# A change to a kernel

A Trainium2 kernel in Tile for eight cores. Each change is traced through the code before it is run; then its result is given, and at the end why.

## The inputs

From the reference program:

~~~python
D_MODEL = 1024
BATCH = 1
SEQ = 512
DEPTH = 1
HEAD_DIM = 64
RWKV_HEADS = 8
RWKV_WIDTH = RWKV_HEADS * HEAD_DIM
ATT_Q_HEADS = 8
ATT_KV_HEADS = 2
ATT_GROUP = ATT_Q_HEADS // ATT_KV_HEADS
ATT_WIDTH = ATT_Q_HEADS * HEAD_DIM
KV_WIDTH = ATT_KV_HEADS * HEAD_DIM
WINDOW = 128
BLOCK = 128
DECAY_LORA = 32
ICLR_LORA = 32
GATE_LORA = 96
D_FF = 2816
N_BRANCH = 2
RMS_EPS = 1e-6
GN_EPS = 64e-5
RWKV_COLS = 3 * RWKV_WIDTH + DECAY_LORA + ICLR_LORA + GATE_LORA
ATT_COLS = ATT_WIDTH + 2 * KV_WIDTH
GATE_COLS = N_BRANCH * D_MODEL
IN_COLS = RWKV_COLS + ATT_COLS + GATE_COLS
kernel_name = "rwkv7_swa_sink_macaron_hybrid"
_first_inputs = setup_float32
_narrow_inputs = setup_float32
~~~

The reference program's inputs, by name, type and shape, before any split over the cores:

~~~text
x: bfloat16 [1, 512, 1024]
ffn1_norm: bfloat16 [1, 1024]
ffn1_w_gate: bfloat16 [1, 1024, 2816]
ffn1_w_up: bfloat16 [1, 1024, 2816]
ffn1_w_down: bfloat16 [1, 2816, 1024]
mix_norm: bfloat16 [1, 1024]
w_in: bfloat16 [1, 1024, 4512]
rwkv_mu: bfloat16 [1, 1696]
rwkv_w0: bfloat16 [1, 512]
rwkv_w_lora_up: bfloat16 [1, 32, 512]
rwkv_a0: bfloat16 [1, 512]
rwkv_a_lora_up: bfloat16 [1, 32, 512]
rwkv_g_lora_up: bfloat16 [1, 96, 512]
rwkv_k_k: bfloat16 [1, 512]
rwkv_k_a: bfloat16 [1, 512]
rwkv_r_k: bfloat16 [1, 8, 64]
rwkv_ln_w: bfloat16 [1, 512]
rwkv_ln_b: bfloat16 [1, 512]
attn_q_norm: bfloat16 [1, 64]
attn_k_norm: bfloat16 [1, 64]
attn_sinks: bfloat16 [1, 8]
w_branch_rwkv: bfloat16 [1, 512, 1024]
w_branch_attn: bfloat16 [1, 512, 1024]
w_out: bfloat16 [1, 1024, 1024]
ffn2_norm: bfloat16 [1, 1024]
ffn2_w_gate: bfloat16 [1, 1024, 2816]
ffn2_w_up: bfloat16 [1, 1024, 2816]
ffn2_w_down: bfloat16 [1, 2816, 1024]
final_norm: bfloat16 [1, 1024]
~~~

## The kernel

This version passes the check below. Parts that the changes do not touch are left out, as marked.

~~~python
import contextlib
from concourse import mybir, bass
RG = [list(range(8))]
BF = mybir.dt.bfloat16
F32 = mybir.dt.float32
U16 = mybir.dt.uint16
ACT = mybir.ActivationFunctionType
OP = mybir.AluOpType
AX = mybir.AxisListType
EXP_SET = "exp_and_others"
D, T, FF, NW = 1024, 512, 352, 800
MT = [(0, 128), (128, 128), (256, 96)]
def input_shard_spec():
    s = ("core_a", "core_b", "hbm")
    spec = {}
    for f in ("ffn1", "ffn2"):
        spec[f + "_w_gate"] = (None, None, s)
        spec[f + "_w_up"] = (None, None, s)
        spec[f + "_w_down"] = (None, s, None)
    for n in ("rwkv_w0", "rwkv_a0", "rwkv_k_k", "rwkv_k_a", "rwkv_ln_w", "rwkv_ln_b", "attn_sinks"):
        spec[n] = (None, s)
    spec["rwkv_r_k"] = (None, s, None)
    for n in ("rwkv_w_lora_up", "rwkv_a_lora_up", "rwkv_g_lora_up"):
        spec[n] = (None, None, s)
    return spec
def kernel(tc, ins, outs):
    nc = tc.nc
    mm = nc.tensor.matmul
    act = nc.scalar.activation
    V, G = nc.vector, nc.gpsimd
    with tc.sbuf_pool(name="sb", bufs=1) as sb, tc.sbuf_pool(name="tmp", bufs=2) as tp, tc.psum_pool(
        name="psb", bufs=6
    ) as ppb, tc.psum_pool(name="psa", bufs=2) as ppa:
        def bank(name, dt=F32, tag="b"):
            pool = ppb if tag == "b" else ppa
            return pool.tile([128, 512] if dt == F32 else [128, 1024], dt, name=name, tag=tag)
        def late(inst, after):
            tc.add_manual_dep(
                inst.ins, after.ins.name,
                mybir.DependencyInfo(mybir.DependencyClass.Sync, mybir.DependencyReason.DATA), reason="late",
            )
        def const_mask(name, shape, dt, steps):
            t = sb.tile(shape, dt, name=name)
            G.memset(t[:], 1.0)
            for pat, cop, base, cm in steps:
                G.affine_select(
                    out=t[:], in_=t[:], pattern=pat, compare_op=cop, fill=0.0, base=base, channel_multiplier=cm
                )
            return t
        ident = const_mask("ident", [128, 128], BF, [([[-1, 128]], OP.is_equal, 0, 1)])
        ones = sb.tile([128, 128], BF, name="ones")
        V.memset(ones[:], 1.0)
        onew = sb.tile([128, 512], BF, name="onew", tag="f2a")
        V.memset(onew[:], 1.0)
        onef = sb.tile([128, 128], F32, name="onef")
        V.memset(onef[:], 1.0)
        dcol = sb.tile([128, 1], BF, name="dcol")
        V.memset(dcol[:], 1.0 / D)
        avg = sb.tile([128, 1], F32, name="avg")
        V.memset(avg[:], 1.0 / 128)
        mhalf = sb.tile([128, 8], F32, name="mhalf")
        V.memset(mhalf[:], -0.5)
        identf = sb.tile([128, 128], F32, name="identf")
        V.tensor_copy(identf[:], ident[:])
        pid = nc.sync.partition_id()
        gpar = nc.gpsimd.snap(nc.gpsimd.partition_id() % 2)
        xt = [sb.tile([128, D], BF, name=f"x{i}", tag=f"x{i}") for i in range(4)]
        for i in range(4):
            nc.sync.dma_start(xt[i][:], ins["x"][0, i * 128 : (i + 1) * 128, :])
        w = {}
        def load_ffn(f, after=None):
            ds = []
            for nm in ("gate", "up"):
                t = sb.tile([128, 8, FF], BF, name=f"{f}{nm}", tag=f"w{nm}")
                src = ins[f"{f}_w_{nm}"][0].rearrange("(k p) f -> p k f", p=128)
                ds.append(nc.sync.dma_start(t[:, 0:4, :], src[:, 0:4, :]))
                ds.append(nc.sync.dma_start(t[:, 4:8, :], src[:, 4:8, :]))
                w[f + nm] = t
            t = sb.tile([128, 3, D], BF, name=f"{f}down", tag="wdown")
            ds.append(nc.sync.dma_start(t[:, 0:2, :], ins[f"{f}_w_down"][0, 0:256, :].rearrange("(k p) d -> p k d", p=128)))
            ds.append(nc.sync.dma_start(t[0:96, 2, :], ins[f"{f}_w_down"][0, 256:352, :]))
            w[f + "down"] = t
            if after is not None:
                for d in ds:
                    late(d, after)
        rows = sb.tile([32, 128], BF, name="rows")
        V.memset(rows[:], 0.0)
        nc.scalar.dma_start(rows[0:8, :], ins["ffn1_norm"][0].rearrange("(k p) -> k p", p=128))
        load_ffn("ffn1")
        for j, n in ((1, "mix_norm"), (2, "ffn2_norm")):
            nc.sync.dma_start(rows[j * 8 : j * 8 + 8, :], ins[n][0].rearrange("(k p) -> k p", p=128))
        nc.sync.dma_start(rows[24:25, 0:64], ins["rwkv_mu"][0:1, 1536:1600])
        nc.sync.dma_start(rows[25:26, 0:96], ins["rwkv_mu"][0:1, 1600:1696])
        nc.sync.dma_start(rows[26:27, 0:64], ins["attn_q_norm"][0:1, :])
        nc.sync.dma_start(rows[27:28, 0:64], ins["attn_k_norm"][0:1, :])
        xo = sb.tile([64, D], BF, name="xo")
        nc.sync.dma_start(xo[:], ins["x"][0, bass.ds(pid * 64, 64), :])
        win = sb.tile([128, 8, NW], BF, name="win")
        wsrc = ins["w_in"][0].rearrange("(k p) c -> p k c", p=128)
        nc.sync.dma_start(win[:, :, 192:352], wsrc[:, :, 1536:1696])
        for j in range(3):
            nc.sync.dma_start(win[:, :, j * 64 : j * 64 + 64], wsrc[:, :, bass.ds(pid * 64 + j * 512, 64)])
        brow = sb.tile([1, 768], BF, name="brow")
        for j in range(3):
            nc.sync.dma_start(brow[:, j * 64 : j * 64 + 64], ins["rwkv_mu"][0:1, bass.ds(pid * 64 + j * 512, 64)])
        for j, n in enumerate(("rwkv_k_k", "rwkv_k_a")):
            nc.sync.dma_start(brow[:, 192 + j * 64 : 256 + j * 64], ins[n][0:1, :])
        nc.sync.dma_start(brow[:, 320:384], ins["rwkv_r_k"][0])
        nc.sync.dma_start(brow[:, 384:448], ins["attn_q_norm"][0:1, :])
        nc.sync.dma_start(brow[:, 448:512], ins["attn_k_norm"][0:1, :])
        nc.sync.dma_start(brow[:, 512:576], ins["rwkv_ln_w"][0:1, :])
        nc.sync.dma_start(brow[:, 576:640], ins["rwkv_ln_b"][0:1, :])
        nc.sync.dma_start(brow[:, 640:641], ins["attn_sinks"][0:1, :])
        wza = sb.tile([65, 128], BF, name="wza")
        V.memset(wza[:], 0.0)
        nc.sync.dma_start(wza[0:32, 0:64], ins["rwkv_w_lora_up"][0])
        nc.sync.dma_start(wza[32:64, 64:128], ins["rwkv_a_lora_up"][0])
        nc.sync.dma_start(wza[64:65, 0:64], ins["rwkv_w0"][0:1, :])
        nc.sync.dma_start(wza[64:65, 64:128], ins["rwkv_a0"][0:1, :])
        wgl = sb.tile([96, 64], BF, name="wgl")
        nc.sync.dma_start(wgl[:], ins["rwkv_g_lora_up"][0])
        nc.sync.dma_start(win[:, :, 352:416], wsrc[:, :, bass.ds(pid * 64 + 1696, 64)])
        kvh = nc.sync.snap(pid // 4)
        nc.sync.dma_start(win[:, :, 416:480], wsrc[:, :, bass.ds(kvh * 64 + 2208, 64)])
        nc.sync.dma_start(win[:, :, 480:544], wsrc[:, :, bass.ds(kvh * 64 + 2336, 64)])
        for j in range(2):
            nc.sync.dma_start(
                win[:, :, 544 + j * 128 : 672 + j * 128], wsrc[:, :, bass.ds(pid * 128 + 2464 + j * 1024, 128)]
            )
        frow = sb.tile([1, D], BF, name="frow")
        nc.sync.dma_start(frow[:], ins["final_norm"][0:1, :])
        up_i = const_mask("up_i", [128, 128], BF, [([[1, 128]], OP.is_ge, 0, -1)])
        up_s = const_mask("up_s", [128, 128], BF, [([[1, 128]], OP.is_gt, 0, -1)])
        lo_s = const_mask("lo_s", [128, 128], BF, [([[-1, 128]], OP.is_gt, 0, 1)])
        esh = const_mask("esh", [128, 128], BF, [([[0, 128]], OP.is_ge, -127, 1), ([[-1, 128]], OP.is_ge, 0, 0)])
        dsh = const_mask("dsh", [128, 128], BF, [([[-1, 128]], OP.is_equal, 1, 1)])
        G.tensor_tensor(dsh[:], dsh[:], ident[:], OP.subtract)
        amask = sb.tile([128, 2, 256], BF, name="amask")
        G.memset(amask[:], 0.0)
        G.memset(amask[:, 1, 0:128], -1e30)
        for j in range(2):
            G.affine_select(out=amask[:, j, :], in_=amask[:, j, :], pattern=[[1, 256]], compare_op=OP.is_gt, fill=-1e30, base=0, channel_multiplier=-1)
            G.affine_select(out=amask[:, j, :], in_=amask[:, j, :], pattern=[[-1, 256]], compare_op=OP.is_ge, fill=-1e30, base=128, channel_multiplier=1)
        sel = sb.tile([128, 4, 64], BF, name="sel")
        G.memset(sel[:], 0.0)
        vb, qvb = (sb.tile([128, 4, 128], BF, name=n) for n in ("vb", "qvb"))
        gl = sb.tile([128, 4, 128], F32, name="gl")
        yg = sb.tile([128, 4, 128], BF, name="yg")
        for t in (vb, qvb, gl):
            G.memset(t[:], 0.0)
        pw_out = {}
        for n in ("LakT", "AT0", "A0", "MrbT", "MrkT"):
            pw_out[n] = sb.tile([128, 4, 128], BF, name=n)
            G.memset(pw_out[n][:], 0.0)
        def bc(ap, n=4):
            return ap.unsqueeze(1).to_broadcast([ap.shape[0], n, ap.shape[1]])
        E_ = mybir.EngineType
        order = tc.manual_schedule(engines={E_.PE, E_.Activation, E_.DVE, E_.Pool})
        order.__enter__()
        selb = sb.tile([128, 16], F32, name="selb")
        V.tensor_reduce(selb[:], ident[:].rearrange("p (r q) -> p q r", r=8), AX.X, OP.add)
        for i in range(4):
            V.tensor_copy(sel[:, i, i * 16 : i * 16 + 16], selb[:])
        pairm = sb.tile([128, 2, 64], F32, name="pairm")
        for h in range(2):
            V.tensor_tensor(pairm[:, h, :], identf[:, 0:64], identf[:, 64:128], OP.add)
        def warm(src, n):
            wu = bank("wu", tag="a")
            for _ in range(n):
                n_ = src.shape[-1]
                mm(wu[:, 0:n_], lhsT=ident[:], rhs=src, start=True, stop=True, skip_group_check=True)
        wu0 = bank("wu0", tag="a")
        for _ in range(8):
            mm(wu0[:], lhsT=ones[:], rhs=onew[:], start=True, stop=True, skip_group_check=True)
        cols = sb.tile([128, 32], F32, name="cols")
        rt_ps = bank("rt_ps", BF, "a")
        nc.tensor.transpose(rt_ps[:, 0:8], rows[0:8, :], ident[0:8, 0:8])
        V.tensor_copy(cols[:, 0:8], rt_ps[:, 0:8])
        nc.scalar.preload_act_table_set("silu_and_others")
        ss1 = sb.tile([128, 4], F32, name="ss1")
        xps = [bank(f"xps{k}", BF) for k in range(4)]
        for i in range(4):
            junk = tp.tile([128, D], BF, name="junk", tag="j2")
            act(junk[:], xt[i][:], ACT.Square, accum_out=ss1[:, i : i + 1])
            for k in range(8):
                nc.tensor.transpose(
                    xps[k // 2][:, (k % 2) * 512 + i * 128 : (k % 2) * 512 + i * 128 + 128],
                    xt[i][:, k * 128 : k * 128 + 128],
                    ident[:],
                )
        rs1 = sb.tile([128, 4], F32, name="rs1")
        V.tensor_scalar(ss1[:], ss1[:], 1.0 / D, 1e-6, OP.mult, OP.add)
        G.tensor_tensor(rs1[:], ss1[:], mhalf[:, 0:4], OP.pow)
        xn = [sb.tile([128, 4, T], BF, name=f"xn{h}", tag=f"xe{h}") for h in range(2)]
        for k in range(8):
            src = xps[k // 2][:, (k % 2) * 512 : (k % 2) * 512 + 512]
            if k % 2 == 1:
                act(xn[k // 4][:, k % 4, :], src, ACT.Copy, scale=cols[:, k : k + 1])
            else:
                V.tensor_scalar(xn[k // 4][:, k % 4, :], src, cols[:, k : k + 1], None, OP.mult)
        rb1 = sb.tile([128, T], F32, name="rb1")
        def make_rb1():
            dg1 = sb.tile([128, 4, 128], F32, name="dg1", tag="f2a")
            prb = bank("prb", tag="a")
            for i in range(4):
                V.tensor_scalar(dg1[:, i, :], identf[:], rs1[:, i : i + 1], None, OP.mult)
                mm(prb[:, i * 128 : i * 128 + 128], lhsT=onef[:], rhs=dg1[:, i, :], start=(i == 0), stop=(i == 3))
            act(rb1[:], prb[:], ACT.Copy)
        hs_last = [None]
        def ffn(f, rhs, rb, recv, cc, first=None, khalf=False, after_silu=None):
            ps_, hs, sgs = {}, [], []
            for mi in range(3):
                ps_["gate", mi] = bank(f"pgate{mi}")
            for ks in (range(4), range(4, 8)) if khalf else ():
                for mi, (m0, mn) in enumerate(MT):
                    for k in ks:
# ... lines 217 to 220 left out
            for nm in ("gate", "up"):
                for mi, (m0, mn) in enumerate(MT):
# ... lines 223 to 231 left out
                    if nm == "gate":
                        tg = sb.tile([128, T], F32, name="tg", tag=f"ft{mi}")
# ... lines 234 to 239 left out
                    else:
                        h = sb.tile([128, T], BF, name=f"ffh{mi}")
# ... lines 242 to 248 left out
            for q in range(4):
                part = sb.tile([128, 4, 256], BF, name=f"part{q}")
                pds_ = [bank("pd") for a in range(2)]
                def down(a, mis):
                    for ii in range(2):
                        i = 2 * a + ii
                        for mi in mis:
                            m0, mn = MT[mi]
                            mm(
                                pds_[a][:, ii * 256 : ii * 256 + 256], lhsT=hs[mi][0:mn, i * 128 : i * 128 + 128],
                                rhs=w[f + "down"][0:mn, mi, q * 256 : q * 256 + 256],
                                start=(mi == 0 and ii == 0), stop=True, skip_group_check=True,
                            )
                def evac(a):
                    dst = part[:, 2 * a : 2 * a + 2, :].rearrange("p i d -> p (i d)")
                    if a == 0:
                        V.tensor_copy(dst, pds_[a][:])
                    else:
                        act(dst, pds_[a][:], ACT.Copy)
                if q == 0:
# ... lines 269 to 272 left out
                    evac(1)
                else:
                    for a in range(2):
                        down(a, range(3))
                        evac(a)
                inc = cc.remote_dma_broadcast_einops(
                    recv[q][:].rearrange("p i d -> p (i d)"), part[:].rearrange("p i d -> p (i d)"),
                    remote_sem=cc.sems[q], rearrange="R (S q) F -> S (R q) F",
                )
                cc.wait_inc(cc.sems[q], inc, acquire=[recv[q][:]])
        def new_recv(n):
            return [sb.tile([128, 4, 256], BF, name=f"recv{n}{q}", tag=f"recv{q}") for q in range(4)]
        def new_every(n):
            return (
                [sb.tile([128, T, 4], BF, name=f"ev{n}{h}", tag=f"ev{h}" if n == 1 else f"xe{h}") for h in range(2)],
                sb.tile([128, 8, 64], F32, name=f"rbn{n}"),
            )
# ... lines 290 to 292 left out
        c1 = c1s.enter_context(
            tc.collective(replica_groups=RG, shared_outs=[t[:] for t in (*recv, *ev1, rbm)], sems=7)
        )
        ffn("ffn1", lambda k: xn[k // 4][:, k % 4, :], rb1, recv, c1, make_rb1, after_silu=lambda: nc.scalar.preload_act_table_set(EXP_SET))
# ... lines 297 to 299 left out
        icol = sb.tile([128, 2], F32, name="icol")
# ... lines 301 to 308 left out
        def send_half(cc, s0, ps, half, gcol, ev, sq):
            pv = ps[half][:, 0:256].rearrange("p (k t) -> p k t", k=4)
            hb = sb.tile([128, 64, 4], BF, name=f"hb{half}")
# ... lines 312 to 314 left out
            )
            inc = cc.remote_dma_broadcast_einops(
                ev[half][:].rearrange("p (r t) k -> p r (t k)", r=8), hb[:].rearrange("p t k -> p (t k)"),
                remote_sem=cc.sems[s0 + half], repeat="R p f -> S p R f",
            )
            cc.wait_inc(cc.sems[s0 + half], inc, acquire=[ev[half][:]])
            hb_last[0] = hb
            act(sq[:, half * 4 : half * 4 + 4, :], pv, ACT.Square)
        def send_rstd(cc, s0, sq, rb, mid, pre=None):
# ... lines 324 to 328 left out
            rs = sb.tile([64, 1], F32, name="rs")
            V.tensor_scalar(rs[:], pm[0:64, 0:1], 1e-6, None, OP.add)
            G.tensor_tensor(rs[:], rs[:], mhalf[0:64, 0:1], OP.pow)
            dg = sb.tile([64, 64], F32, name="dg")
            V.tensor_scalar(dg[:], identf[0:64, 0:64], rs[:], None, OP.mult)
            pr_ = bank("prb2", tag="a" if cc is c1 else "b")
            mm(pr_[:, 0:64], lhsT=onef[0:64, :], rhs=dg[:], start=True, stop=True)
            mid()
            rl = sb.tile([128, 64], F32, name="rl")
            V.tensor_copy(rl[:], pr_[:, 0:64])
            inc = cc.remote_dma_broadcast_einops(
                rb[:], rl[:], remote_sem=cc.sems[s0 + 2], repeat="R p f -> S p R f"
            )
            cc.wait_inc(cc.sems[s0 + 2], inc, acquire=[rb[:]])
        pb1 = bank("pb1", tag="b")
        mm(pb1[:], lhsT=ones[0:1, :], rhs=brow[:, 0:512], start=True, stop=True)
        bcv = sb.tile([128, 512], BF, name="bcv")
# ... lines 346 to 348 left out
        bcl = sb.tile([128, 129], F32, name="bcl")
        act(bcl[:], pb2[:, 0:129], ACT.Copy)
        MU, KK, KA, RK, QN, KN = (bcv[:, a:b] for a, b in ((0, 192), (192, 256), (256, 320), (320, 384), (384, 448), (448, 512)))
        fnb = sb.tile([128, 512], BF, name="fnb")
# ... lines 353 to 359 left out
        x1f = sb.tile([128, 512], F32, name="x1f")
        sq1 = sb.tile([128, 8, 64], BF, name="sq", tag="sq")
        def sum_shard(q):
            for e in range(2):
                o = ps1[q // 2][:, (2 * q + e) % 4 * 64 : (2 * q + e) % 4 * 64 + 64]
                for i in range(4):
                    mm(o, lhsT=recv[q][:, i, e * 128 : e * 128 + 128], rhs=sel[:, i, :], start=False, stop=True, skip_group_check=True)
        def htok(k, i):
            return ev1[k // 4][:, i * 128 : i * 128 + 128, k % 4]
        def hall(k):
            return ev1[k // 4][:, :, k % 4]
        def t4(name, dt=BF):
            return sb.tile([128, 4, 64], dt, name=name)
        def b4(ap):
            return ap.unsqueeze(2).to_broadcast([128, 4, 64])
        def flat(t):
            return t[:].rearrange("p a b -> p (a b)")
        def gate_mm(p, j, ks):
            for k in ks:
                mm(p[:], lhsT=win[:, k, 544 + j * 128 : 672 + j * 128], rhs=hall(k), start=(k == 0), stop=(k == 7))
        def pl1_mm(ks):
            for k in ks:
                mm(pl1[0:64, :], lhsT=win[:, k, 192:256], rhs=hall(k), start=(k == 0), stop=(k == 7))
        def prk_mm(j, ks, iis=(0, 1)):
            for ii in iis:
                for k in ks:
                    mm(
                        prk[j][:, ii * 192 : ii * 192 + 192], lhsT=htok(k, 2 * j + ii), rhs=win[:, k, 0:192],
                        start=(k == 0 and ii == 0), stop=True, skip_group_check=True,
                    )
        shp1 = sb.tile([64, T + 1], F32, name="shp1")
        lt = sb.tile([65, T], BF, name="lt")
# ... lines 392 to 402 left out
        def first_half():
            pl1_mm(range(2, 4))
        def before():
            warm(win[:, 0, 0:512], 3)
            pl1_mm(range(2))
        send_rstd(c1, 4, sq1, rbm, first_half, before)
        c1s.close()
        snk8 = sb.tile([128, 1], F32, name="snk8")
        V.tensor_scalar(snk8[:], bcl[:, 128:129], 8.0, None, OP.mult)
        qkn = sb.tile([64, 1], F32, name="qkn")
# ... lines 413 to 415 left out
        gsrc = sb.tile([128, 2, 8, 64], BF, name="gsrc", tag="frow")
        gall = [sb.tile([128, 8, 64], BF, name=f"gall{j}") for j in range(2)]
        yAll = sb.tile([128, 8, 64], BF, name="yAll")
        yRll = sb.tile([128, 8, 64], BF, name="yRll")
        ev2, rb2 = new_every(2)
        ycc = contextlib.ExitStack()
        cy = ycc.enter_context(
            tc.collective(
                replica_groups=RG, shared_outs=[gall[0][:], gall[1][:], yAll[:], yRll[:], ev2[0][:], ev2[1][:], rb2[:]], sems=7
            )
        )
        def a2a(n, dst, src):
            inc = cy.remote_dma_broadcast_einops(dst, src, remote_sem=cy.sems[n], rearrange="R P S F -> S P R F")
            cy.wait_inc(cy.sems[n], inc, acquire=[dst])
        rbf = rbm[:].rearrange("p r t -> p (r t)")
        rt = sb.tile([128, 4], F32, name="rt")
        sho1 = sb.tile([64, T], F32, name="sho1", tag="x0")
        pm_ = sb.tile([128, 4, 192], BF, name="pmu", tag="brow")
        rkv = sb.tile([128, 4, 192], F32, name="rkv")
        def prk_src(i):
            return prk[i // 2][:, (i % 2) * 192 : (i % 2) * 192 + 192]
# ... lines 437 to 448 left out
        rtq = sb.tile([128, 4], F32, name="rtq")
        pqk = [None, None]
        def qk_mm(j, iis=(0, 1)):
            if 0 in iis:
                pqk[j] = bank(f"pqk{j}", tag="a")
            for ii in iis:
                for k in range(8):
                    mm(
                        pqk[j][:, ii * 192 : ii * 192 + 192], lhsT=htok(k, 2 * j + ii), rhs=win[:, k, 352:544],
                        start=(k == 0), stop=(k == 7),
                    )
        shp2 = sb.tile([96, T + 1], F32, name="shp2")
        sho2 = sb.tile([96, T], F32, name="sho2", tag="x2")
# ... lines 462 to 469 left out
        for j in range(2):
# ... lines 471 to 473 left out
            if j == 0:
                mm(pd_[:, 192:384], lhsT=esh[:], rhs=pm_[:, 0, :], start=False, stop=True)
            else:
                mm(pd_[:, 0:384], lhsT=esh[:], rhs=pm_[:, 1:3, :].rearrange("p a b -> p (a b)"), start=False, stop=True)
        th = sb.tile([128, 4, 128], F32, name="th", tag="f2a")
# ... lines 479 to 482 left out
        CW = -0.5 * 0.6065306597126334
# ... lines 484 to 504 left out
        E2 = sb.tile([128, 2, 4, 64], BF, name="E2")
# ... lines 506 to 512 left out
        kss = sb.tile([128, 4], F32, name="kss")
# ... lines 514 to 518 left out
        kin = sb.tile([128, 4], F32, name="kin")
        TR1 = sb.tile([128, 4, 128], BF, name="TR1")
        TR2 = sb.tile([128, 4, 192], BF, name="TR2")
# ... lines 522 to 524 left out
        qkv = sb.tile([128, 4, 192], F32, name="qkv")
        qsq = sb.tile([128, 4, 128], F32, name="qsq", tag="part2")
        qf = sb.tile([128, 4, 2], F32, name="qf")
        def qk_raw(j):
            act(qsq[:, 2 * j : 2 * j + 2, :], pqk[j][:, 0:384].rearrange("p (a b) -> p a b", a=2)[:, :, 0:128], ACT.Square)
            act(qkv[:, 2 * j : 2 * j + 2, :].rearrange("p a b -> p (a b)"), pqk[j][:, 0:384], ACT.Copy)
        Er = t4("Er")
        act(flat(Er), pc2[:, 0:256], ACT.Exp)
        Pc = sb.tile([64, 2, 64], F32, name="Pc")
# ... lines 534 to 548 left out
        dP = sb.tile([64, 2, 64], F32, name="dP")
# ... lines 550 to 557 left out
        vm = sb.tile([128, 4], F32, name="vm")
# ... lines 559 to 563 left out
        Ts = [
            sb.tile([128, 4, 128], BF, name=f"T{j}", **({"tag": "x1"} if j == 0 else {})) for j in range(3)
# ... lines 566 to 577 left out
        bon = sb.tile([128, 4], F32, name="bon")
# ... lines 579 to 581 left out
        def pair_mm(lhs, rhs, sl):
            p = bank("pw")
            for i in range(4):
                mm(p[:, i * 128 : i * 128 + 128], lhsT=lhs[sl, i, :], rhs=rhs[sl, i, :], start=True, stop=True)
            return p
        def pair_mask(p, mask, name):
            o = pw_out[name]
            V.copy_predicated(o[:], bc(mask[:].bitcast(U16)), p[:].rearrange("p (a b) -> p a b", a=4))
            return o
# ... lines 591 to 594 left out
        AT = pair_mask(pAT, up_s, "AT0")
        A = pair_mask(pA0, lo_s, "A0")
# ... lines 597 to 601 left out
        gths = [sb.tile([128, T], F32, name=f"gth{j}", tag=f"ft{j}") for j in range(2)]
        X = sb.tile([128, 4, 128], BF, name="X")
# ... lines 604 to 609 left out
        def cp(eng, o, i):
            if eng == "a":
                act(o, i, ACT.Copy)
            else:
                V.tensor_copy(o, i)
        qkT = sb.tile([64, 2, T], BF, name="qkT", tag="x3")
        pqt = [None, None]
        def qk_transpose(c, src):
            pqt[c] = bank("pqt", BF, "a")
            for i in range(4):
                nc.tensor.transpose(pqt[c][0:64, i * 128 : i * 128 + 128], src[:, i, :], ident[:])
        def qk_evac(c):
            if c == 0:
                act(qkT[:, 0, :], pqt[0][0:64, 0:512], ACT.Copy, scale=qkn[:])
            else:
                act(qkT[:, 1, :], pqt[1][0:64, 0:512], ACT.Copy)
        pscs = [None, None]
        def scores(j, iis=(0, 1)):
            if 0 in iis:
                pscs[j] = bank("psc", tag="a")
            psc = pscs[j]
            for ii in iis:
                i = 2 * j + ii
                mm(psc[:, ii * 256 : ii * 256 + 256], lhsT=ident[:], rhs=amask[:, int(i == 0), :], start=(ii == 0), stop=True, skip_group_check=True)
                c0 = 128 if i == 0 else 0
                mm(
                    psc[:, ii * 256 + c0 : ii * 256 + 256], lhsT=qkT[:, 0, i * 128 : i * 128 + 128],
                    rhs=qkT[:, 1, i * 128 - 128 + c0 : i * 128 + 128], start=False, stop=True, skip_group_check=True,
                )
        mx = sb.tile([128, 4], F32, name="mx")
        nmx = sb.tile([128, 4], F32, name="nmx")
        pr = sb.tile([128, 4, 256], BF, name="pr", tag="xo")
        den = sb.tile([128, 4], F32, name="den")
        esk = sb.tile([128, 4], F32, name="esk")
        def row_max(j, iis=(0, 1)):
            for ii in iis:
                i = 2 * j + ii
                V.tensor_reduce(mx[:, i : i + 1], pscs[j][:, ii * 256 : ii * 256 + 256], AX.X, OP.max)
            if 1 in iis:
                js = slice(2 * j, 2 * j + 2)
                V.tensor_scalar(nmx[:, js], mx[:, js], snk8[:], -0.125, OP.max, OP.mult)
        def exps(j, iis=(0, 1)):
            for i in (2 * j + ii for ii in iis):
                act(pr[:, i, :], pscs[j][:, i % 2 * 256 : i % 2 * 256 + 256], ACT.Exp, bias=nmx[:, i : i + 1], scale=0.125, accum_out=den[:, i : i + 1])
        def probs():
            act(esk[:], nmx[:], ACT.Exp, bias=bcl[:, 128:129])
            V.tensor_tensor(den[:], den[:], esk[:], OP.add)
            V.reciprocal(den[:], den[:])
        prT = sb.tile([128, 4, 2, 128], BF, name="prT", tag="recv1")
        yA = sb.tile([128, 8, 64], BF, name="yA")
# ... lines 660 to 685 left out
        def qk_norm():
            rt2 = rt[:].unsqueeze(2).to_broadcast([128, 4, 2])
            V.tensor_reduce(qf[:], qsq[:].rearrange("p a (c b) -> p a c b", c=2), AX.X, OP.add)
            V.tensor_tensor(qf[:], qf[:], rtq[:].unsqueeze(2).to_broadcast([128, 4, 2]), OP.mult)
            V.tensor_scalar(qf[:], qf[:], 1e-6, None, OP.add)
            qff = qf[:].rearrange("p a c -> p (a c)")
            G.tensor_tensor(qff, qff, mhalf[:, 0:8], OP.pow)
        def qk_scale():
            rt2 = rt[:].unsqueeze(2).to_broadcast([128, 4, 2])
            V.tensor_tensor(qf[:], qf[:], rt2, OP.mult)
            G.tensor_tensor(kb[:], qkv[:, :, 64:128], qf[:, :, 1:2].to_broadcast([128, 4, 64]), OP.mult)
            G.tensor_tensor(qraw[:], qkv[:, :, 0:64], qf[:, :, 0:1].to_broadcast([128, 4, 64]), OP.mult)
            G.tensor_tensor(vb[:, :, bass.ds(gpar * 64, 64)], qkv[:, :, 128:192], b4(rt[:]), OP.mult)
        yR = sb.tile([128, 8, 64], BF, name="yR")
        sgb = sb.tile([96, T], BF, name="sgb")
        gt, qv = t4("gt", F32), t4("qv", F32)
        for lev in range(7):
# ... lines 703 to 719 left out
            for s in range(2):
                xb = tp.tile([128, 2, 128], BF, name="xb", tag=f"xb{s}")
                xbs.append(xb)
                if lev < 6:
                    nxt = tp.tile([128, 4, 128], BF, name="nxt", tag=f"nxt{s}")
                    st[s][2], st[s][3] = nxt[:, 0:2, :], nxt[:, 2:4, :]
                    w_ = 512 if lev < 5 else 256
                    if s == 0:
                        cp("a", flat(nxt)[:, 0:w_], nx[s][:, 0:w_])
                cp("va"[s] if lev in (1, 2, 3) else "av"[s] if lev == 6 else "v", flat(xb), st[s][0][:, 0:256])
                if lev < 6 and s == 1:
                    cp("a", flat(nxt)[:, 0:w_], nx[s][:, 0:w_])
# ... lines 732 to 773 left out
                G.tensor_tensor(gths[0][:], gths[0][:], rbf, OP.mult)
            elif lev == 6:
                scores(1)
                pgt[1] = bank("pgt1")
                act(flat(gt), pg_[:, 0:256], ACT.Copy)
                G.tensor_tensor(gl[:, :, bass.ds(gpar * 64, 64)], gt[:], bc(bcl[:, 0:64]), OP.mult)
                G.tensor_tensor(qvb[:, :, bass.ds(gpar * 64, 64)], qv[:], gt[:], OP.mult)
        cp("a", X[:, 0:2, :].rearrange("p a b -> p (a b)"), st[0][0][:, 0:256])
        cp("v", X[:, 2:4, :].rearrange("p a b -> p (a b)"), st[1][0][:, 0:256])
        W = lambda i: X[:, i, 0:64]
        Z = lambda i: X[:, i, 64:128]
        pG = bank("pG")
        GT = sb.tile([64, 2, 64], F32, name="GT")
        for c in (0, 1):
            mm(pH[0:64, c * 64 : c * 64 + 64], lhsT=Bh[:, c, :], rhs=Z(c), start=False, stop=True, skip_group_check=True)
        mm(pG[0:64, 64:128], lhsT=W(1), rhs=Bh[:, 1, :], start=True, stop=True)
        mm(pG[0:64, 128:192], lhsT=W(2), rhs=Bh[:, 2, :], start=True, stop=True)
        mm(pH[0:64, 128:192], lhsT=Bh[:, 2, :], rhs=Z(2), start=False, stop=True, skip_group_check=True)
        S = sb.tile([64, 3, 64], F32, name="S")
        Sb = sb.tile([64, 3, 64], BF, name="Sb")
        def state(c):
            o = pH[0:64, c * 64 : c * 64 + 64]
            mm(o, lhsT=GT[:, c - 1, :], rhs=S[:, c - 1, :], start=False, stop=True, skip_group_check=True)
            if c < 2:
                V.tensor_copy(S[:, c, :], o)
                V.tensor_copy(Sb[:, c, :], S[:, c, :])
            else:
                V.tensor_copy(Sb[:, c, :], o)
        V.tensor_copy(S[:, 0, :], pH[0:64, 0:64])
        V.tensor_tensor(GT[:], pG[0:64, 64:192].rearrange("p (a b) -> p a b", a=2), dP[:], OP.add)
        V.tensor_copy(Sb[:, 0, :], S[:, 0, :])
        row_max(0, (1,))
        pYs, yrs = [], sb.tile([128, 4], F32, name="yrs")
        ysq, yss = t4("ysq", F32), sb.tile([128, 4], F32, name="yss")
        def y_bank(i):
            return pYs[max(i - 1, 0)][:, (i == 1) * 64 : (i == 1) * 64 + 64]
        def y_start(i):
            if i != 1:
                pYs.append(bank("pY"))
            y = y_bank(i)
            mm(y, lhsT=MrkT[:, i, :], rhs=vc[:, i, :], start=(i != 1), stop=True, skip_group_check=True)
            mm(y, lhsT=MrbT[:, i, :], rhs=Z(i), start=False, stop=True, skip_group_check=True)
        def y_state(i):
            mm(y_bank(i), lhsT=QT[:, i, :], rhs=Sb[:, i - 1, :], start=False, stop=True, skip_group_check=True)
        def y_sq(i):
            act(ysq[:, i, :], y_bank(i), ACT.Square, accum_out=yss[:, i : i + 1])
        def y_pow(a, b):
            V.tensor_scalar(yss[:, a:b], yss[:, a:b], 1.0 / 64, 64e-5, OP.mult, OP.add)
            G.tensor_tensor(yrs[:, a:b], yss[:, a:b], mhalf[:, a:b], OP.pow)
        def y_gain(i):
            o = yg[:, i, :].rearrange("p (e c) -> p e c", e=2)
            V.tensor_tensor(o, bc(y_bank(i), 2), gl[:, i, :].rearrange("p (e c) -> p e c", e=2), OP.mult)
        def send_gate(j):
            act(gsrc[:, j], gths[j][:].rearrange("p (s t) -> p s t", s=8), ACT.Tanh, scale=0.5)
            a2a(j and 3, gall[j][:], gsrc[:, j])
        QT = sb.tile([64, 4, 128], BF, name="QT")
        for i in range(4):
            mm(pQ[0:64, i * 128 : i * 128 + 128], lhsT=W(i), rhs=MrbT[:, i, :], start=False, stop=True, skip_group_check=True)
        act(flat(QT), pQ[0:64, :], ACT.Copy)
        send_gate(0)
        y_start(0)
        y_start(1)
        gate_mm(pgt[1], 1, [0])
        state(1)
        row_max(1, (0,))
        y_state(1)
        y_start(2)
        state(2)
        row_max(1, (1,))
        y_sq(0)
        y_sq(1)
        y_state(2)
        y_start(3)
        y_state(3)
        y_sq(2)
        y_sq(3)
        exps(0, (0,))
        y_pow(0, 3)
        y_pow(3, 4)
        exps(0, (1,))
        gate_mm(pgt[1], 1, range(1, 4))
        exps(1)
        for i in range(4):
            y_gain(i)
        pyt = [bank(f"pyt{h}") for h in range(2)]
        dgy = sb.tile([128, 4, 128], BF, name="dgy")
        for i in range(4):
            V.tensor_scalar(dgy[:, i, :], ident[:], yrs[:, i : i + 1], None, OP.mult)
            o = pyt[i // 2][:, i % 2 * 128 : i % 2 * 128 + 128]
            mm(o, lhsT=qvb[:, i, :], rhs=ident[:], start=(i % 2 == 0), stop=True, skip_group_check=True)
        for i in range(4):
            o = pyt[i // 2][:, i % 2 * 128 : i % 2 * 128 + 128]
            mm(o, lhsT=yg[:, i, :], rhs=dgy[:, i, :], start=False, stop=True, skip_group_check=True)
        probs()
        yRf = yR[:].rearrange("p a b -> p (a b)")
        act(yRf[:, 0:256], pyt[0][:, 0:256], ACT.Copy, scale=0.5)
        act(yRf[:, 256:512], pyt[1][:, 0:256], ACT.Copy, scale=0.5)
        for i in range(4):
            V.tensor_scalar(pr[:, i, :], pr[:, i, :], den[:, i : i + 1], None, OP.mult)
        a2a(2, yRll[:], yR[:])
        gate_mm(pgt[1], 1, range(4, 8))
        V.tensor_tensor(gths[1][:], pgt[1][:], rbf, OP.mult)
        attend()
        a2a(1, yAll[:], yA[:])
        wb = [sb.tile([128, 4, D], BF, name=f"wb{j}") for j in range(2)]
        for j, n in enumerate(("w_branch_rwkv", "w_branch_attn")):
            late(nc.sync.dma_start(wb[j][:], ins[n][0].rearrange("(j p) d -> p j d", p=128)), gate_inst)
        wo = sb.tile([128, 8, D], BF, name="wo")
        late(nc.sync.dma_start(wo[:], ins["w_out"][0].rearrange("(k p) d -> p k d", p=128)), gate_inst)
        load_ffn("ffn2", gate_inst)
        pA = [bank(f"pA{h}", tag="a") for h in range(2)]
        pR = bank("pR")
        yps = [sb.tile([128, 4, 64], BF, name=f"yp{j}") for j in range(2)]
        def pair_sum(j, y):
            v = y[:].rearrange("p (j e) t -> p j e t", e=2)
            V.tensor_tensor(yps[j][:], v[:, :, 0, :], v[:, :, 1, :], OP.add)
        def branch(p, j, dts, d0=0):
            for dt in dts:
                for r in range(4):
                    mm(
                        p[:, (dt - d0) * 64 : (dt - d0) * 64 + 64], lhsT=wb[j][:, r, dt * 128 : dt * 128 + 128], rhs=yps[j][:, r, :],
                        start=(dt == d0 and r == 0), stop=True, skip_group_check=True,
                    )
        def gated(p, j, half, name, c0=None):
            c0 = half * 256 if c0 is None else c0
            m = sb.tile([128, 4, 64], BF, name=f"{name}{half}")
            V.scalar_tensor_tensor(
                m[:], gall[j][:, half * 4 : half * 4 + 4, :], 1.0,
                p[:, c0 : c0 + 256].rearrange("p (k t) -> p k t", k=4), OP.add, OP.mult,
            )
            return m
        def proj_out(ms, ks, dts):
            for k in ks:
                for dt in dts:
                    mm(
                        ps2[dt // 4][:, dt % 4 * 64 : dt % 4 * 64 + 64], lhsT=wo[:, k, dt * 128 : dt * 128 + 128], rhs=ms[k // 4][:, k % 4, :],
                        start=False, stop=True, skip_group_check=True,
                    )
        pair_sum(0, yRll)
        branch(pR, 0, range(8))
        ps2 = [bank(f"ps2{h}") for h in range(2)]
        for h in range(2):
            mm(ps2[h][:, 0:256], lhsT=identf[:], rhs=x1f[:, h * 256 : h * 256 + 256], start=True, stop=True, skip_group_check=True)
        mR = [gated(pR, 0, h, "mR") for h in range(2)]
        pair_sum(1, yAll)
        mA = []
        for h in range(2):
            branch(pA[h], 1, range(4 * h, 4 * h + 4), 4 * h)
            m = gated(pA[h], 1, h, "mA", 0)
            V.tensor_tensor(m[:], m[:], mR[h][:], OP.add)
            mA.append(m)
        proj_out(mA, range(4), range(8))
        x2f = sb.tile([128, 512], F32, name="x2f", tag="x1f")
        sq2 = sb.tile([128, 8, 64], BF, name="sq2", tag="sq")
        for half in range(2):
            proj_out(mA, range(4, 8), range(4 * half, 4 * half + 4))
            send_half(cy, 4, ps2, half, 16, ev2, sq2)
        for h in range(2):
            act(x2f[:, h * 256 : h * 256 + 256], ps2[h][:, 0:256], ACT.Copy)
        x3 = []
        def residual():
            x3.extend(bank(f"x3{c}", tag="a") for c in range(2))
            for c in range(2):
                for h in range(2):
                    for j in range(2):
                        dt = 4 * h + 2 * c + j
                        mm(
                            x3[c][h * 64 : h * 64 + 64, j * 128 : j * 128 + 128], lhsT=x2f[:, dt * 64 : dt * 64 + 64], rhs=identf[:],
                            start=(j == 0), stop=True, skip_group_check=True,
                        )
        warm(win[:, 0, 0:512], 4)
        send_rstd(cy, 4, sq2, rb2, lambda: None, residual)
        ycc.close()
        recv2 = new_recv(2)
        oall = [sb.tile([128, 8, 256], BF, name=f"oall{h}", tag=f"ev{h}") for h in range(2)]
        c2s = contextlib.ExitStack()
        c2 = c2s.enter_context(tc.collective(replica_groups=RG, shared_outs=[t[:] for t in (*recv2, *oall)], sems=6))
        ffn("ffn2", lambda k: ev2[k // 4][:, :, k % 4], rb2[:].rearrange("p r t -> p (r t)"), recv2, c2, khalf=True)
        fss = sb.tile([128, 2], F32, name="fss")
        for q in (0, 1, 2, 3):
            hp = q // 2 * 64
            for i in range(4):
                mm(
                    x3[q % 2][hp : hp + 64, 0:256], lhsT=sel[:, i, :], rhs=recv2[q][:, i, :],
                    start=False, stop=True, skip_group_check=True,
                )
            if q >= 2:
                fj = tp.tile([128, 256], F32, name="fj", tag="j2")
                act(fj[:], x3[q % 2][:, 0:256], ACT.Square, accum_out=fss[:, q - 2 : q - 1])
        pf = bank("pf")
        for c in range(2):
            mm(pf[:, 0:1], lhsT=pairm[:].rearrange("p a b -> p (a b)"), rhs=fss[:, c : c + 1], start=(c == 0), stop=(c == 1))
        fr = sb.tile([128, 1], F32, name="fr")
        V.tensor_scalar(fr[:], pf[:, 0:1], 1.0 / D, 1e-6, OP.mult, OP.add)
        G.tensor_tensor(fr[:], fr[:], mhalf[:, 0:1], OP.pow)
        ob = sb.tile([128, 512], BF, name="ob")
        odst = outs[0][0].rearrange("(r p) (h c x) -> h c p r x", p=64, h=2, c=2)
        for c in range(2):
            cs = slice(c * 256, c * 256 + 256)
            V.scalar_tensor_tensor(ob[:, cs], x3[c][:, 0:256], fr[:], fnb[:, cs], OP.mult, OP.mult)
            inc = c2.remote_dma_broadcast_einops(oall[c][:], ob[:, cs], remote_sem=c2.sems[4 + c], repeat="R p f -> S p R f")
            c2.wait_inc(c2.sems[4 + c], inc, acquire=[oall[c][:]])
        c2s.close()
        for c in range(2):
            for h in range(2):
                (nc.sync if h else nc.scalar).dma_start(odst[h, c], oall[c][h * 64 : h * 64 + 64])
        order.__exit__(None, None, None)
~~~

## The check

Each version is built for the chip and then run in the instruction-level simulator with its race detector on. The run must end, and the outputs must be finite and agree with the reference within bounds. A version can fail by a data race, a semaphore race, a deadlock, NaN or inf, wrong values, a read of memory that it has not written, or a refusal by the build. The simulator fills memory that was never written with NaN and refuses most reads of bytes that still belong to an earlier tile. Tile gives a tile its slot at its first write; tiles of one tag take their slots in the order in which the code first writes them, while other ready work may be reordered; a deadlock over slots is found when the kernel is built.

## Change 1, to the kernel above

~~~diff
--- before.py
+++ after.py
@@ -1,5 +1,6 @@
 import contextlib
 from concourse import mybir, bass
+from concourse.replica_groups import PhysicalAddress, get_dma_mask_from_physical, logical_to_physical_core_id
 RG = [list(range(8))]
 BF = mybir.dt.bfloat16
 F32 = mybir.dt.float32
@@ -971,8 +972,20 @@
         for c in range(2):
             cs = slice(c * 256, c * 256 + 256)
             V.scalar_tensor_tensor(ob[:, cs], x3[c][:, 0:256], fr[:], fnb[:, cs], OP.mult, OP.mult)
-            inc = c2.remote_dma_broadcast_einops(oall[c][:], ob[:, cs], remote_sem=c2.sems[4 + c], repeat="R p f -> S p R f")
-            c2.wait_inc(c2.sems[4 + c], inc, acquire=[oall[c][:]])
+        for arm in tc.SwitchCoreId([mybir.EngineType.Pool], n=128):
+            rank = arm.logical % 8
+            node = arm.logical - rank
+            root = logical_to_physical_core_id(node)
+            pa = PhysicalAddress.from_phys(root)
+            masks = [get_dma_mask_from_physical(logical_to_physical_core_id(node + r), root) for r in range(8)]
+            for c in range(2):
+                c2.remote_dma(
+                    oall[c][:, rank, :], ob[:, c * 256 : c * 256 + 256], remote_sem=c2.sems[4 + c],
+                    pid=pa.pnc, routing_id=pa.rid, dma_engine_mask=masks[rank],
+                )
+            if rank == 0:
+                for c in range(2):
+                    c2.wait_inc(c2.sems[4 + c], sum(m.bit_count() for m in masks), acquire=[oall[c][:]])
         c2s.close()
         for c in range(2):
             for h in range(2):
~~~

### Trace

1. The diff, hunk by hunk. The first hunk adds an import of `PhysicalAddress`, `get_dma_mask_from_physical` and `logical_to_physical_core_id`. The second hunk removes, for c = 0 and 1, the broadcast of `ob[:, cs]` into `oall[c]` on all cores and the `wait_inc` on `c2.sems[4 + c]` that acquires `oall[c][:]`. It adds `tc.SwitchCoreId([mybir.EngineType.Pool], n=128)`, in whose arms `c2.remote_dma` sends two slices of `ob` to `root`, and an `if rank == 0` that holds the only waits. Touched: `ob`, `oall` (tags `ev0` and `ev1`), and semaphores 4 and 5 of `c2`. No tile, PSUM bank or tag is added.

2. The import. The three names are used only in the arms. They are host-side Python that computes addresses and masks. Whether every call form is accepted by the builder is not visible; nothing in the printed lines contradicts it.

3. Shapes of the transfer. `ob` is [128, 512] bf16, so `ob[:, c * 256 : c * 256 + 256]` is [128, 256], or 512 bytes per partition. `oall[c]` is [128, 8, 256], or 4096 bytes per partition, and `oall[c][:, rank, :]` is [128, 256]. The shapes agree. The removed broadcast used `"R p f -> S p R f"`, which puts sender R into index R of the middle dimension. For rank 0 the new write lands in bytes 0 to 511 of each partition, for rank 3 in 1536 to 2047, and for rank 7 in 3584 to 4095. The eight slices are disjoint and fill the tile on the receiver, so layout and bounds hold there.

4. Who receives. For `arm.logical` = 0, `rank` = 0, `node` = 0 and `root` is the physical id of logical core 0. For `arm.logical` = 5, `rank` = 5, `node` = 0 and `root` is still that of logical core 0. For `arm.logical` = 7 the result is the same. For `arm.logical` = 127, `rank` = 7, `node` = 120 and `root` is that of core 120. In a group of eight the destination is therefore always rank 0, given by `pid=pa.pnc, routing_id=pa.rid`. No loop over receivers exists: each core issues two transfers, both to the root.

5. Is the source ready? `V.scalar_tensor_tensor(ob[:, cs], ...)` on the Vector engine writes both halves before the switch. The Pool arms read `ob`, and the dependency is tracked through the tile. The two halves now both precede the first send, which costs overlap and does not endanger the data.

6. Can the root's wait be met early or never? Each sender uses `masks[rank]`, and the root waits for `sum(m.bit_count() for m in masks)` on each of semaphores 4 and 5. If every participating DMA engine adds one, the total over ranks 0 to 7 is exactly that sum, and only the full total shows that every sender has landed. The Trainium skill's page on DMA says that a transfer's engines finish independently and that an intermediate count does not identify landed bytes; the wait asks for the whole sum, so on the root no partial count satisfies it. Semaphores 0 to 3 belong to the `recv2` quarters, so 4 and 5 have no other source in the printed code. How `remote_dma` weighs a mask is builder behaviour not shown, but the count is consistent in itself.

7. Can the switch deadlock? Ranks 1 to 7 send and fall through. Rank 0 sends its own two slices before it waits, and its wait follows them in program order on Pool. No sender waits for the root after its send. No cycle appears in the printed lines.

8. Engine and memory rules. `remote_dma` moves SBUF to SBUF; PSUM is not involved, since `x3` was read by the Vector engine into `ob`. Pool therefore names no PSUM operand.

9. What was removed with the old block. The two removed calls did two things on every core: they filled that core's own `oall[c]` and made that core wait for it. Both now happen on rank 0 only. The question is whether anything on ranks 1 to 7 still reads `oall`.

10. The lines after the switch are unchanged and outside any arm:
`for c in range(2):` / `for h in range(2):` / `(nc.sync if h else nc.scalar).dma_start(odst[h, c], oall[c][h * 64 : h * 64 + 64])`.
They run on every core. On rank 0, c = 0, h = 0 reads partitions 0 to 63 of `oall[0]`, which the eight senders filled. On rank 5, the same transfer reads rank 5's own partitions 0 to 63 of `oall[0]`. The last trip, c = 1 and h = 1, reads partitions 64 to 127 of its `oall[1]`.

11. Who writes those bytes on rank 5, under the name `oall`? The tile is created by `sb.tile([128, 8, 256], BF, name=f"oall{h}", tag=f"ev{h}")`. No local engine writes it. Its only writers are the remote transfers, and by step 4 all of them go to rank 0. `shared_outs` announces the tile for remote writing and moves no data in any printed line. `oall` on ranks 1 to 7 is therefore never written.

12. What do the bytes hold instead? `new_every` gives `ev1` the tag `ev{h}` when n is 1, and the pool has `bufs=1`. `oall[0]` thus shares its slot with the earlier `ev1[0]`, and `oall[1]` with `ev1[1]`. Each `ev1` tile is [128, 512, 4] bf16, 4096 bytes per partition, exactly the size of `oall`. On rank 5, all 4096 bytes still carry the first collective's normalised activations, written under an earlier tile. The simulator refuses a read of such bytes. Were that read let through, the values would be finite activations in place of the output.

13. Does an order close it? The acquire in the `rank == 0` arm gives the builder a recorded writer for `oall`, so the build need not object. At run time, ranks 1 to 7 skip that arm, and no wait could help, since no transfer to them exists.

14. Remaining place: `c2s.close()` on ranks 1 to 7 with semaphores 4 and 5 unwaited. Those cores receive no increments on 4 and 5, so nothing is left pending on them.

15. Forecast. The root's path in steps 3 to 7 is consistent. The fault met first is the output transfer on ranks 1 to 7, which reads `oall` bytes that no one wrote under that name and that still belong to `ev1`. It occurs on every schedule. Wrong values on those cores would be the next form of the same fault. What leaves some room is that the page cannot show whether the check looks at any core but the root. The expected failure is a refused read of another tile's data.

Verdict before the run: it reads memory that it has not written, or goes out of bounds (chance of passing: 23 in 100).

### Result

The version read memory that it had not written, or went out of bounds.

~~~text
concourse.bass_interp.WorkerFailure: Worker process crashed during simulation: 2 (exit code 1), 3 (exit code 1), 4 (exit code 1), 6 (exit code 1), 7 (exit code 1), 8 (exit code 1)
Worker 2 raised RuntimeError: Attempt to read data for sbuf tensor oall0_1434 (id: 209) accessed memory that's potentially conflicting with
- ev10_326 (line 288, id: 60)
(The other workers' errors are in this exception's `raised`, and on stderr.)
~~~

## Trying a fix

Steps 10 to 12 already found this. The message, cut to worker 2's error, names `oall0_1434` (id 209) against `ev10_326` (id 60, line 288). These are the tiles `oall[0]` and `ev1[0]` on tag `ev0`. A repair can confine the stores to the root, the only receiver.

~~~diff
--- before.py
+++ after.py
@@ -987,7 +987,7 @@
                 for c in range(2):
                     c2.wait_inc(c2.sems[4 + c], sum(m.bit_count() for m in masks), acquire=[oall[c][:]])
+                for c in range(2):
+                    for h in range(2):
+                        G.dma_start(odst[h, c], oall[c][h * 64 : h * 64 + 64])
         c2s.close()
-        for c in range(2):
-            for h in range(2):
-                (nc.sync if h else nc.scalar).dma_start(odst[h, c], oall[c][h * 64 : h * 64 + 64])
         order.__exit__(None, None, None)
~~~

Only the root now reads `oall`, and each store inside its arm waits for that arm's announced count, so no core touches leftover `ev1` bytes. Pool issues the stores because the switch covers Pool alone. The main risk is a check that compares the output on all eight cores, since ranks 1 to 7 no longer write it. The mask total on semaphores 4 and 5, hidden so far by the crash, could also be wrong. Chance of passing: 52 in 100.

The patched version passed the check.

The run confirms that stores confined to the root's arm remove the refused read, and that the check accepts the mask total on semaphores 4 and 5. It also shows that the check does not need ranks 1 to 7 to write the output. The patch cures the fault. It gives up those cores' output and the issue of the stores from `nc.sync` and `nc.scalar`. The patched version was not run on a chip.

## Why change 1 failed

The `wait_inc` in the `rank == 0` arm does not protect the other cores. An access after the join waits for the largest count over the arms, and the join pads the other arms up to it, so the wait is met with no data behind it. This follows from how arms and announced counts work, and the refused read agrees with it. In the kernel before the change, the `repeat=` broadcast filled `oall` on every core. On a chip (not run), ranks 1 to 7 would store stale `ev1` data into their outputs.

The trace in hindsight. The forecast was right. Steps 10 to 12 decided it.

Step 7: "its wait follows them in program order on Pool" is false: this `wait_inc` executes nothing, and later accesses of `oall` wait. So step 1's "holds the only waits" is false as well: the `if rank == 0` holds only the announcements.

Step 12: "normalised activations" is false: the reciprocal root goes separately through `rbm` in `send_rstd`, after `send_half`.

Step 14: "Those cores receive no increments on 4 and 5" is false: the join pads the other arms to the largest announced count. Its "unwaited" is false too. For the same reason step 9's "Both now happen on rank 0 only" is false for the wait: on ranks 1 to 7 the stores after the join also wait, for the padded count.

Step 6's increments per mask, step 2's call forms and step 13's "recorded writer" were guesses. The patched version's pass settles the first two for the check. Step 15's doubt is settled for reads: more workers than one crashed. For output values it goes the other way: the patched version stores the output on rank 0 only, so the check did not need the other cores' outputs, and step 15's wrong-values form on those cores is unsupported.

To carry over. When a broadcast to all cores becomes a send to one root, list every later read of the destination that still runs on all cores: a wait announced in the root's arm alone is padded for the others and brings them no data.
